# A change to a kernel

A Trainium2 kernel in raw Bass. Each change is traced through the code before it is run; then its result is given, and at the end why.

## The inputs

From the reference program:

~~~python
D_MODEL = 1024
BATCH = 1
SEQ = 512
DEPTH = 2
GRID_W = 64
CTX_LEN = 256
A_GROUPS = 4
A_GROUP_DIM = 128
A_WIDTH = A_GROUPS * A_GROUP_DIM
B_WIDTH = 512
CONV_WIDTH = 31
CONV_PAD = (CONV_WIDTH - 1) // 2
AB_IN = A_WIDTH + 2 * B_WIDTH
AB_MIX = A_WIDTH + B_WIDTH
C_HEADS = 4
C_KV_HEADS = 2
C_GROUP = C_HEADS // C_KV_HEADS
C_HEAD_DIM = 128
C_WIDTH = C_HEADS * C_HEAD_DIM
C_KV_WIDTH = C_KV_HEADS * C_HEAD_DIM
D_HEADS = 4
D_NOPE = 128
D_ROPE = 64
D_V = 128
Q_LORA = 384
KV_LORA = 256
D_WIDTH = D_HEADS * D_V
CD_IN = C_WIDTH + 2 * C_KV_WIDTH + Q_LORA + KV_LORA + D_ROPE
CD_SPLITS = [C_WIDTH, C_WIDTH + C_KV_WIDTH, C_WIDTH + 2 * C_KV_WIDTH,
             C_WIDTH + 2 * C_KV_WIDTH + Q_LORA, C_WIDTH + 2 * C_KV_WIDTH + Q_LORA + KV_LORA]
CD_MIX = C_WIDTH + D_WIDTH
Q_BLOCK = 128
ROPE_THETA = 10000.0
N_GROUPS = 4
EXPERTS_PER_GROUP = 8
N_EXPERTS = N_GROUPS * EXPERTS_PER_GROUP
TOP_K = 2
EXPERT_FF = 512
EXPERT_BLOCK = 128
N_MOD = 6
RMS_EPS = 1e-6
DEPTH_2 = 1
def setup_inputs(seed=0):
    out = dict(first_inputs(seed))
    for name, value in second_inputs(seed + 1).items():
        if name != "x":
            out[name + "_2"] = value
    return out
def setup_inputs(seed=0):
    import zlib
    import numpy as np
    out = dict(_drawn_inputs(seed))
    spreads = {}
    factors = {'ctx': 4.233,
     'norm_mix_g': 3.633,
     'conv_b': 6.257,
     'conv_norm_g': 4.451,
     'q_norm_g': 8.0,
     'k_norm_g': 8.0,
     'cq_norm_g': 8.0,
     'ckv_norm_g': 8.0,
     'w_uq': 2.687,
     'router_grp_b': 5.963,
     'router_exp_b': 7.002,
     'norm_ffn1_2': 2.935,
     'norm_mix_2': 4.056,
     'cmp_pe_k_2': 8.0,
     'cmp_pe_v_2': 3.309,
     's5_a_re_2': 64.0,
     's5_a_im_2': 17.019,
     's5_log_dt_2': 20.285,
     's5_b_re_2': 29.726,
     's5_b_im_2': 32.011,
     's5_c_re_2': 31.025,
     's5_c_im_2': 31.909,
     's5_b_glu_2': 64.0,
     'norm_ffn2_2': 3.22,
     'norm_ple_2': 52.584}
    for name, (base, spread) in spreads.items():
        noise = np.random.default_rng([zlib.crc32(name.encode()), seed]).standard_normal(out[name].shape)
        drawn = base * np.exp(spread * noise) if base else spread * noise
        out[name] = jnp.asarray(drawn.astype(out[name].dtype))
    for name, factor in factors.items():
        out[name] = (out[name] * factor).astype(out[name].dtype)
    return out
~~~

## The kernel

This version passes the check below. Parts that the changes do not touch are left out, as marked.

~~~python
import concourse.bass as bass
from concourse import mybir
from contextlib import ExitStack
import numpy as np
F32 = mybir.dt.float32
U32 = mybir.dt.uint32
ALU = mybir.AluOpType
ACT = mybir.ActivationFunctionType
AX = mybir.AxisListType.X
EPS = 1e-6
NEG = -1e30
VEC = [("mod_b", 96), ("nmix", 16), ("nffn", 16), ("conv_b", 4), ("conv_g", 4), ("conv_w", 124),
       ("q_g", 1), ("k_g", 1), ("cq_g", 3), ("ckv_g", 2), ("fin_g", 8), ("n1", 8), ("nmix2", 8),
# ... lines 14 to 20 stand in the diff
        at[name] = (n, n + w)
        n += w
    return at, n
VCOL, NVEC = columns(VEC)
KCOL, NKON = columns(KON)
class Lane:
    def __init__(self, name, sem, chain):
        self.name, self.sem, self.chain, self.n = name, sem, chain, 0
        self.items, self.seen = [], {}
    def wait(self, *toks):
        for t in toks:
            if t is None:
                continue
            if isinstance(t, list):
                self.wait(*t)
                continue
            s, v = t
            if self.seen.get(id(s), 0) < v:
                self.seen[id(s)] = v
                self.items.append((None, s, v))
    def last(self):
        return (self.sem, self.n) if self.n else None
    def do(self, fn, *toks, chain=None):
        self.wait(*toks)
        if self.chain if chain is None else chain:
            self.wait(self.last())
        self.n += 1
        self.items.append((fn, self.sem, 1))
        return (self.sem, self.n)
    def put(self, fn, *toks):
        self.wait(*toks)
        self.items.append((fn, None, 0))
# ... lines 53 to 70 left out
        self.ap, self.free, self.held = ap, [], False
class Slot:
    def __init__(self, ap):
        self.ap, self.free, self.held = ap, [], False
def build(nc, I, out, upto=99):
# ... lines 76 to 80 left out
    PE = Lane("pe", sem("s_pe"), False)
    V = Lane("dve", sem("s_dve"), True)
    A = Lane("act", sem("s_act"), True)
    G = Lane("pool", sem("s_pool"), True)
    SP = Lane("sp", sem("s_sp"), False)
    compute = [PE, V, A, G]
    rings = {}
    part = [""]
    def dma_token(lane):
        kind = part[0] + ("g" if lane is G else "h")
        if kind not in rings:
            rings[kind] = [[sem(f"{kind}{i}"), 0] for i in range(8 if part[0] else 32)], [0]
        cells, at = rings[kind]
        cell = cells[at[0] % len(cells)]
        at[0] += 1
        if cell[1]:
            lane.wait((cell[0], cell[1]))
        cell[1] += 16
        return cell[0], cell[1]
    def dma(lane, dst, src, *toks):
        lane.wait(*toks)
        s, v = dma_token(lane)
        lane.items.append((lambda e: e.dma_start(dst, src), s, 16))
        return (s, v)
    def gather(dst, src, idx, *toks):
        G.wait(*toks)
# ... lines 107 to 111 left out
    def where(name, flag, tok, body):
        lanes = compute + [SP]
        for x in lanes:
            x.wait(tok, x.last())
        old = [(x.items, dict(x.seen), x.n) for x in lanes]
        for x in lanes:
            x.items = []
        part[0] = name
        body()
        part[0] = ""
        for x, (items, seen, n) in zip(lanes, old):
            if x.items:
                items.append(("if", None, (flag, x.items, x.n - n)))
            x.items, x.seen = items, seen
    xT = sb("xT", 6144)
    hT = sb("hT", 6144)
    NSLOT, SLOT = 6, 4096
# ... lines 129 to 142 left out
    def bank():
        while banks[bnext[0] % 8].held:
            bnext[0] += 1
        b = banks[bnext[0] % 8]
        bnext[0] += 1
        return b
    def slot():
        assert not all(s.held for s in slots)
# ... lines 151 to 154 left out
        s.held = True
        return s
    def take(n):
        i = next(i for i in range(NSLOT - n + 1) if not any(s.held for s in slots[i:i + n]))
        got = slots[i:i + n]
        for s in got:
            s.held = True
        return ring[:, i * SLOT:(i + n) * SLOT], [t for s in got for t in s.free], got
    def give(got, *toks):
        for s in got:
            s.free, s.held = list(toks), False
    class Weights:
        def __init__(self, src, nk, n, rows=None, tok=None):
            self.slot, self.n = slot(), n
            dst = self.slot.ap[:, 0:nk * n]
            if rows is not None:
                self.tok = gather(dst, src, rows, tok, self.slot.free)
            else:
                if len(src.shape) == 3:
                    dst = dst.rearrange("p (k n) -> p k n", k=nk)
                self.tok = dma(SP, dst, src, self.slot.free)
            self.slot.free = []
        def __call__(self, kt, a, b):
            return self.slot.ap[:, kt * self.n + a:kt * self.n + b]
        def done(self, tok):
            self.slot.free, self.slot.held = [tok], False
    top = [0]
    def mark(reset=True):
        toks = [x.last() for x in compute]
        for lane in compute:
            lane.wait(*[t for t in toks if t is not None and t[0] is not lane.sem or lane is not PE])
        if reset:
            top[0] = 0
    def alloc(n):
        a = top[0]
        top[0] += n
        assert top[0] <= NSCR, top[0]
        return scr[:, a:a + n]
    def k(name):
        a, b = KCOL[name]
        return KC[:, a:b]
    def vec(name, i=0, n=1):
        a = VCOL[name][0] + i
        return VC[:, a:a + n]
    def mm(o, l, r, start, stop, *toks, inc=False):
        fn = lambda e: e.matmul(o, l, r, start=start, stop=stop)
        return PE.do(fn, *toks) if inc else PE.put(fn, *toks)
    def tr(o, i, *toks, inc=False):
        n = i.shape[0]
        fn = lambda e: e.transpose(o, i, k("id")[0:n, 0:n])
        return PE.do(fn, *toks) if inc else PE.put(fn, *toks)
    def tt(lane, o, a, b, op, *toks, chain=None):
        return lane.do(lambda e: e.tensor_tensor(o, a, b, op), *toks, chain=chain)
    def ts(lane, o, a, s1, s2, op0, op1, *toks, chain=None):
        if op1 is None:
            return lane.do(lambda e: e.tensor_scalar(o, a, s1, None, op0), *toks, chain=chain)
        return lane.do(lambda e: e.tensor_scalar(o, a, s1, s2, op0, op1), *toks, chain=chain)
    def stt(lane, o, a, s, b, op0, op1, *toks, chain=None):
        return lane.do(lambda e: e.scalar_tensor_tensor(out=o, in0=a, scalar=s, in1=b, op0=op0, op1=op1),
                       *toks, chain=chain)
    def cp(lane, o, a, *toks, chain=None):
        if lane is A:
            return A.do(lambda e: e.activation(o, a, ACT.Copy), *toks, chain=chain)
        return lane.do(lambda e: e.tensor_copy(o, a), *toks, chain=chain)
    def act(o, a, f, *toks, chain=None, **kw):
        return A.do(lambda e: e.activation(o, a, f, **kw), *toks, chain=chain)
    def red(o, a, op, *toks, chain=None):
        return V.do(lambda e: e.tensor_reduce(o, a, AX, op), *toks, chain=chain)
    def recip(o, a, *toks, chain=None):
        return V.do(lambda e: e.reciprocal(o, a), *toks, chain=chain)
    MUL, ADD, SUB, MAX, MIN = ALU.mult, ALU.add, ALU.subtract, ALU.max, ALU.min
    def chunks(T):
        return [(a, min(512, T - a)) for a in range(0, T, 512)]
    def group(terms, sink, N, M=128, first=()):
        b = bank()
        PE.wait(b.free, *first)
        o = b.ap[0:M, 0:N]
        for j, (l, r, w) in enumerate(terms):
            t = mm(o, l, r, j == 0, j == len(terms) - 1, *w, inc=j == len(terms) - 1)
        b.free = [sink(o, t)]
        return t
    def rstd_of(src, nk, T, dim, dst, sq, *toks):
        cs = chunks(T)
        bs = [bank() for _ in cs]
        used = [None, None]
        for b in bs:
            PE.wait(b.free)
        for kt in range(nk):
            s = sq[:, (kt % 2) * T:(kt % 2) * T + T]
            q = act(s, src(kt), ACT.Square, used[kt % 2], *toks, chain=False)
            for (a, n), b in zip(cs, bs):
                t = mm(b.ap[:, 0:n], k("ones"), s[:, a:a + n], kt == 0, kt == nk - 1, q,
                       inc=True)
            used[kt % 2] = t
        for (a, n), b in zip(cs, bs):
# ... lines 250 to 252 left out
            t2 = recip(d, d, r)
# ... lines 254 to 257 left out
    for lane in compute:
        lane.wait(t_k, t_v, t_x)
    t = G.do(lambda e: e.memset(hT[:, 0:1024], 0.0))
    t_fill = [dma(G, yrows[128 * b:128 * b + 128, :], hT[:, 0:1024], t) for b in range(32, 43)]
    X = lambda kt, a=0, n=768: xT[:, kt * 768 + a:kt * 768 + a + n]
    H = lambda kt, a=0, n=768: hT[:, kt * 768 + a:kt * 768 + a + n]
    def modulation(l):
        row = alloc(2048)
        scv = alloc(16)
        t_s = act(scv, vec("cc", 0, 16), ACT.Silu)
        free = [None] * 4
        for u in range(12):
            w = Weights(I["mod_w"][l, u], 8, 512)
            rr = row[0:2, (u % 4) * 512:(u % 4) * 512 + 512]
            def sink(o, t):
                return cp(V, rr, o, t, free[u % 4])
# ... lines 274 to 282 left out
            bias = vec("mod_b", l * 48 + 4 * u, 4)[:, :, None].broadcast_to([128, 4, 2])
# ... lines 284 to 288 left out
    def adaln(l, which, gname, T):
# ... lines 290 to 296 left out
        for kt in range(8):
            for r, (a, n) in enumerate(chunks(T)):
                t = stt(V, H(kt, a, n), X(kt, a, n), AM[:, 2 * kt + r:2 * kt + r + 1], rs[:, a:a + n],
                        MUL, MUL, t, chain=False)
                t2 = act(H(kt, a, n), H(kt, a, n), ACT.Identity, t, chain=False, bias=mod(l, which, kt, r))
        mark()
        return t2
    def fourier_conv():
        T = 768
# ... lines 306 to 313 left out
        sg = [alloc(512), alloc(256)]
        used = [None, None]
# ... lines 316 to 342 left out
        tb, tfree, tslots = take(1)
# ... lines 344 to 363 left out
        wo = [Weights(I["w_out_ab"][u], 8, 512) for u in range(2)]
        A.wait(tfree)
# ... lines 366 to 383 left out
    def moe(l):
        NT = 6 if l == 0 else 4
        T = NT * 128
# ... lines 387 to 389 left out
        rb = alloc(36)
# ... lines 391 to 420 left out
        gm, gi, goh, gt = small(1), small(1), small(4), small(4)
# ... lines 422 to 432 left out
        m1, i1, o1, m2, i2, o2, tmp = small(1), small(1), small(8), small(1), small(1), small(8), small(8)
# ... lines 434 to 453 left out
        cnt, ov, oe, os_ = alloc(32), alloc(32), alloc(32), alloc(32)
# ... lines 455 to 483 left out
        oa, ob = alloc(2 * 128), alloc(2 * 43)
        rtb = bank()
        used = [None, None]
# ... lines 487 to 496 left out
        rtb.free = [V.do(lambda e: e.tensor_copy(rt[:, 0:NB], rtb.ap[:, 0:NB]), used[1], used[0])]
# ... lines 498 to 509 left out
        at = alloc(512)
        yb = hst
        G.wait(all_rows)
# ... lines 513 to 536 left out
        def gate_up(b):
            wg, wu = W[b][0:2]
            def prod(w):
                bb = bank()
                PE.wait(bb.free)
# ... lines 542 to 560 left out
        def down(b):
            wd = W[b][2]
            y = yb[:, (b % 2) * 1024:(b % 2) * 1024 + 1024]
            for q in range(2):
                bb = bank()
                PE.wait(bb.free)
# ... lines 567 to 597 left out
        def further():
            y_free[:] = [[], []]
            blocks(32, NB)
            G.wait(*y_tok[32:])
        blocks(0, 32)
        G.wait(*y_tok)
# ... lines 604 to 606 left out
        for i in range(NT):
# ... lines 608 to 611 left out
            ty = stt(V, y1, y2, w2[:, i, :], y1, MUL, ADD, g2)
            for q in range(2):
                bb = bank()
# ... lines 615 to 617 left out
                for j in range(4):
                    c = 4 * q + j
                    x = X(c, 128 * i, 128)
                    tv = stt(V, x, bb.ap[:, 128 * j:128 * j + 128], mod(l, 5, c, 1 if i >= 4 else 0), x, MUL, ADD,
# ... lines 622 to 625 left out
    def head_norm(ps, t, dst, gain, n, tmp):
# ... lines 627 to 630 left out
        PE.wait(b.free)
        t2 = mm(b.ap[:, 0:n], k("ones"), sq[:, 0:n], True, True, q, inc=True)
        b.free = [ts(V, rs[:, 0:n], b.ap[:, 0:n], 1.0 / 128, EPS, MUL, ADD, t2)]
# ... lines 634 to 636 left out
    def rope_to(x, C, S, rot, tmp, n, *toks):
        b = bank()
        PE.wait(b.free)
        t = mm(b.ap[:, 0:n], rot, x, True, True, *toks, inc=True)
        tt(V, tmp[:, 0:n], b.ap[:, 0:n], S, MUL, t)
        b.free = [V.last()]
        tt(V, x, x, C, MUL)
        return tt(V, x, x, tmp[:, 0:n], ADD)
    def attention():
        T = 768
        big, bfree, bslots = take(2)
        used = [0]
        def more(n):
            a = used[0]
            used[0] += n
            assert used[0] <= 2 * SLOT
            return big[:, a:a + n]
        for lane in compute:
            lane.wait(*bfree)
        qT = [alloc(512) for _ in range(4)]
# ... lines 657 to 661 left out
        tmp = alloc(1024)
        rC, rS, dC, dS = more(512), more(512), more(512), more(512)
        t_rope = [dma(A, d, I["rope"][i]) for i, d in enumerate((rC, rS, dC, dS))]
        V.wait(*t_rope)
# ... lines 666 to 698 left out
        for lane in (V, A):
            lane.wait(t_h)
# ... lines 701 to 710 left out
        A.wait(PE.last())
        t = rstd_of(lambda m: ck[m], 2, T, 256, rs, sq, V.last())
        for m in range(2):
            t_c = stt(V, ck[m], ck[m], vec("ckv_g", m), rs, MUL, MUL)
        hp[0] = 0
        for lane in (V, A):
            lane.wait(t_c, PE.last())
# ... lines 718 to 737 left out
        wo = [Weights(I["w_out_cd"][u], 8, 512) for u in range(2)]
        ready = [V.last(), A.last(), PE.last()]
        for lane in (PE, V, A):
            lane.wait(*ready)
        P = [more(T), alloc(T), alloc(T)]
        PT = [more(T) for _ in range(2)]
        spare = [rS, dC, dS, more(512)]
        oT = [cq[0], cq[1], cq[2], rC] + spare
        st = alloc(24)
        pt_free, p_free = [None, None], [None] * 3
        def scores(n, h, c):
            j = n % 3
            p, s = P[j], st[:, 8 * j:8 * j + 8]
            if h < 4:
                scale = 128.0 ** -0.5
                terms = [(qT[h][:, 128 * c:128 * c + 128], lambda a, w: kT[h // 2][:, a:a + w])]
            else:
                g = h - 4
                scale = 192.0 ** -0.5
                r0 = 64 * (g % 2)
                terms = [(qn[g][:, 128 * c:128 * c + 128], lambda a, w: kn[g][:, a:a + w]),
                         (qr[g // 2][r0:r0 + 64, 128 * c:128 * c + 128], lambda a, w: kr[r0:r0 + 64, a:a + w])]
            bb = []
            for a, w in chunks(T):
                b = bank()
                PE.wait(b.free)
# ... lines 764 to 768 left out
            tm = ts(V, s[:, 2:3], s[:, 0:1], s[:, 1:2], -scale, MAX, MUL)
            for i, (b, a, w, t) in enumerate(bb):
                b.free = [act(p[:, a:a + w], b.ap[:, 0:w], ACT.Exp, tm, p_free[j], chain=False, bias=s[:, 2:3],
                              scale=scale, accum_out=s[:, 3 + i:4 + i])]
            return A.last()
        def normal(n, te):
            j = n % 3
            s = st[:, 8 * j:8 * j + 8]
            tt(V, s[:, 5:6], s[:, 3:4], s[:, 4:5], ADD, te, chain=False)
            tr_ = recip(s[:, 6:7], s[:, 5:6])
            return ts(G, P[j], P[j], s[:, 6:7], None, MUL, None, tr_, chain=False)
        def values(n, h, c, tp):
            p, q, j = P[n % 3], PT[n % 2], n % 2
            evs = []
            for i0 in (0, 4):
                w = min(4, 6 - i0)
                b = bank()
                for i in range(w):
                    t = tr(b.ap[:, 128 * i:128 * i + 128], p[:, 128 * (i0 + i):128 * (i0 + i) + 128], tp, b.free,
                           inc=i == w - 1)
# ... lines 789 to 793 left out
            PE.wait(b.free)
# ... lines 795 to 800 left out
        todo = [(h, c) for h in range(8) for c in range(4)]
# ... lines 802 to 809 left out
        ta = A.last()
# ... lines 811 to 818 left out
    def norm_to(gname, dst):
        sq, rs = alloc(1024), alloc(512)
        t = rstd_of(lambda kt: X(kt, 0, 512), 8, 512, 1024, rs, sq)
        for kt in range(8):
            t2 = stt(V, dst(kt), X(kt, 0, 512), vec(gname, kt), rs, MUL, MUL, t, chain=False)
        mark()
        return t2
    def ffn(name, gname):
        th = norm_to(gname, lambda kt: H(kt, 0, 512))
        sg = [alloc(512), alloc(512)]
        g = alloc(22 * 512)
        n = 0
        used = [None, None]
        for u in range(6):
            w1 = Weights(I[name + "w1"][:, :, 512 * u:min(512 * u + 512, 2816)], 8, min(512, 2816 - 512 * u))
            w3 = Weights(I[name + "w3"][:, :, 512 * u:min(512 * u + 512, 2816)], 8, min(512, 2816 - 512 * u))
            for m in range(4 if u < 5 else 2):
                j = n % 2
                n += 1
                group([(w1(kt, 128 * m, 128 * m + 128), H(kt, 0, 512), (w1.tok, th)) for kt in range(8)],
                      lambda o, t: act(sg[j], o, ACT.Silu, t, used[j], chain=False), 512)
                t1, ta = PE.last(), A.last()
                c = 4 * u + m
                group([(w3(kt, 128 * m, 128 * m + 128), H(kt, 0, 512), (w3.tok, th)) for kt in range(8)],
                      lambda o, t: tt(V, g[:, 512 * c:512 * c + 512], sg[j], o, MUL, t, ta, chain=False), 512)
                used[j] = V.last()
            w1.done(t1)
            w3.done(PE.last())
        tg = V.last()
        acc = [bank() for _ in range(8)]
        for u in range(6):
            nk = 4 if u < 5 else 2
            w2 = Weights(I[name + "w2"][:, 4 * u:4 * u + nk, :], nk, 1024)
            for m in range(8):
                for kt in range(nk):
                    f = 4 * u + kt
                    t = mm(acc[m].ap, w2(kt, 128 * m, 128 * m + 128), g[:, 512 * f:512 * f + 512], f == 0, f == 21,
                           w2.tok, tg, acc[m].free if f == 0 else None, inc=f == 21 or (m == 7 and kt == nk - 1))
                if f == 21:
                    acc[m].free = [stt(V, X(m, 0, 512), acc[m].ap, 0.5, X(m, 0, 512), MUL, ADD, t, chain=False)]
            w2.done(t)
        mark()
    def final_norm(gname, store):
        sq, rs = alloc(1024), alloc(512)
        t = rstd_of(lambda kt: X(kt, 0, 512), 8, 512, 1024, rs, sq)
        for kt in range(8):
            t2 = stt(V, X(kt, 0, 512), X(kt, 0, 512), vec(gname, kt), rs, MUL, MUL, t, chain=False)
# ... lines 866 to 880 stand in the diff
        V.wait(*t_rope)
# ... lines 882 to 899 stand in the diff
            def sink(o, t):
                for br in range(2):
                    for g in range(2):
                        d = vp[:, (br * 4 + i) * 320 + 64 + 128 * g:(br * 4 + i) * 320 + 128 + 128 * g]
                        cp(A, d, o[:, br * 128 + 64 * g:br * 128 + 64 * g + 64], t, z, chain=False)
# ... lines 905 to 928 stand in the diff
                PE.wait(b.free, tw)
                for l in range(32):
                    t = mm(b.ap[:, 0:62], cw[l // 16](l % 16, 128 * m, 128 * m + 128)[r0:r0 + 64, :],
                           kp[r0:r0 + 64, 62 * l:62 * l + 62], l == 0, l == 31, cw[l // 16].tok, inc=l == 31)
                b.free = [act(hid[:, (2 * br + m) * 62:(2 * br + m) * 62 + 62], b.ap[:, 0:62],
                              ACT.Gelu_apprx_tanh, t, chain=False)]
# ... lines 935 to 1036 stand in the diff
        tt(V, th, im, dt, MUL, t)
# ... lines 1038 to 1052 stand in the diff
        tt(V, t1, r, si, MUL)
        tt(V, br_, t0, re, MUL)
        tt(V, t2_, t1, im, MUL)
        tt(V, br_, br_, t2_, ADD)
        tt(V, bi_, t1, re, MUL)
        tt(V, t2_, t0, im, MUL)
        tt(V, bi_, bi_, t2_, SUB)
        tt(V, t0, re, re, MUL)
        tt(V, t1, im, im, MUL)
        tt(V, t0, t0, t1, ADD)
        recip(t0, t0)
        tt(V, br_, br_, t0, MUL)
        tt(V, bi_, bi_, t0, MUL)
        V.do(lambda e: e.memset(er3[:, :, 0:1], 1.0))
        V.do(lambda e: e.memset(ei3[:, :, 0:1], 0.0))
# ... lines 1068 to 1077 stand in the diff
            tt(V, hi_r, hi_r, x, SUB)
            tt(V, hi_i, lo_i, ub, MUL)
            tt(V, x, lo_r, vb, MUL)
            tt(V, hi_i, hi_i, x, ADD)
            tt(V, t0, ur, ur, MUL)
            tt(V, t1, ui, ui, MUL)
            tt(V, ui, ur, ui, MUL)
# ... lines 1085 to 1161 stand in the diff
        sg = [alloc(512), alloc(512)]
        t_p = dma(A, pT.rearrange("p (k t) -> p k t", k=2), I["pT"])
        wp = Weights(I["w_ple"], 2, 1024)
        wg = [Weights(I["w_ple_gate"][u], 8, 512) for u in range(2)]
        used = [None, None]
        for m in range(8):
            w, j = wg[m // 4], m % 2
            group([(w(kt, 128 * (m % 4), 128 * (m % 4) + 128), H(kt, 0, 512), (w.tok, th)) for kt in range(8)],
                  lambda o, t: act(sg[j], o, ACT.Sigmoid, t, used[j], chain=False), 512)
            if m % 4 == 3:
                w.done(PE.last())
            ta = A.last()
            def sink(o, t):
                tt(V, sg[j], sg[j], o, MUL, t, ta)
                return tt(V, X(m, 0, 512), X(m, 0, 512), sg[j], ADD)
            group([(wp(kt, 128 * m, 128 * m + 128), pT[:, 512 * kt:512 * kt + 512], (wp.tok, t_p)) for kt in range(2)],
                  sink, 512)
            used[j] = V.last()
        wp.done(PE.last())
        mark()
# ... lines 1182 to 1187 left out
    for n, step in enumerate(steps[:upto]):
        if n == 1:
            for lane in compute:
                lane.wait(*t_fill)
        step()
        bounds.append([(x.name, x.n) for x in compute])
    t_o = dma(SP, out, xT[:, :].rearrange("p (k t) -> p k t", k=8)[:, :, 0:512], V.last(), A.last(), PE.last())
    SP.wait(*[(s, c) for name in ("g", "h") for s, c in rings[name][0] if c])
    with ctx:
        block = ctx.enter_context(nc.Block())
        block.sync(lambda e: SP.emit(e))
        block.tensor(lambda e: PE.emit(e))
        block.vector(lambda e: V.emit(e))
        block.scalar(lambda e: A.emit(e))
        block.gpsimd(lambda e: G.emit(e))
def constants():
    c = {}
    p = np.arange(128)
    c["id"] = np.eye(128)
    c["ones"] = np.ones((128, 128))
    c["tri"] = (p[:, None] < p[None, :]) * 1.0
    J = np.zeros((128, 128))
    J[p[1::2], p[0::2]] = -1
    J[p[0::2], p[1::2]] = 1
    c["J"] = J
    J2 = np.zeros((128, 128))
    for h in (0, 64):
        for i in range(32):
            J2[h + i + 32, h + i] = -1
            J2[h + i, h + i + 32] = 1
# ... lines 1218 to 1224 stand in the diff
    c["c01"] = np.where(ok, 1.0, 0).reshape(128, 124)
    c["p"] = p[:, None]
    a = 2 * np.pi * (np.outer(p, p) % 128) / 128
    c["dft"] = np.concatenate([np.cos(a), np.sin(a)], 1)
    kon = np.concatenate([c[n] for n, _ in KON], 1).astype(np.float32)
    dft = {}
    for L in (512, 256):
        i = np.arange(L)
        a = 2 * np.pi * (np.outer(i, i) % L) / L
        s = 1 / np.sqrt(L * 128)
        m = np.stack([np.cos(a) * s, -np.sin(a) * s]).reshape(2 * L // 128, 128, L)
        dft[L] = np.ascontiguousarray(m.transpose(1, 0, 2)).astype(np.float32)
    tt = np.arange(512)
    f = lambda x: np.asarray(x, np.float32)
    def axial(dim):
        n = dim // 4
        inv = f(10000.0) ** (-np.arange(n, dtype=np.float32) / f(n))
        ang = np.concatenate([f(tt // 64)[:, None] * inv, f(tt % 64)[:, None] * inv], 1)
        return ang[:, (p % dim) // 2].T
    inv = f(10000.0) ** (-np.arange(32, dtype=np.float32) / f(32))
    a2 = (f(tt)[:, None] * inv)[:, p % 32].T
    rope = []
    for a in (axial(128), axial(64), a2):
        rope += [np.cos(a.astype(np.float64)), np.sin(a.astype(np.float64))]
    return kon, dft, np.stack(rope).astype(np.float32)
def arrays_of(x):
# ... lines 1251 to 1258 left out
    kon, dft, rope = constants()
# ... lines 1260 to 1322 left out
    o["w_glu"] = tiles(x["s5_w_glu_2"][0])
# ... lines 1324 to 1341 left out
~~~

## The check

Each version is built for the chip and then run in the instruction-level simulator with its race detector on. The run must end, and the outputs must be finite and agree with the reference within bounds. A version can fail by a data race, a semaphore race, a deadlock, NaN or inf, wrong values, a read of memory that it has not written, or a refusal by the build. The simulator fills memory that was never written with NaN and refuses most reads of bytes that still belong to an earlier tile. The race detector takes semaphore waits and drains, with what follows from them, as order. Queue order serves between TensorE's matmuls and transposes, except in the row-tile case below; on another engine it does not order a compute instruction's write after an earlier compute instruction's read, whatever the distance. It also counts as data races, when nothing orders them, two engines on one PSUM bank and 32-partition quadrant, reads included; two matmuls from different row tiles of one tiling mode into one bank and quadrant; and two Pool instructions in which different Q7 cores both read or both write the same 16 partitions, the cores being counted from each operand's start partition. A wait on an engine's compute instruction covers its earlier compute instructions. Most reads of SBUF or PSUM bytes last written under another tensor's name are refused, padding included.

## Change 1, to the kernel above

~~~diff
--- before.py
+++ after.py
@@ -14,7 +14,7 @@
        ("n2", 8), ("nple", 8), ("nfin2", 8), ("s5_re", 16), ("s5_im", 16), ("s5_dt", 16),
        ("s5_d", 4), ("b_glu", 4), ("cc", 16), ("pe", 32)]
 KON = [("id", 128), ("ones", 128), ("tri", 128), ("J", 128), ("J2", 128), ("iota", 128), ("tok", 6),
-       ("diag", 128), ("cmask", 124), ("c01", 124), ("p", 1), ("dft", 256)]
+       ("diag", 512), ("cmask", 124), ("c01", 124), ("p", 1), ("dft", 256)]
 def columns(table):
     at, n = {}, 0
     for name, w in table:
@@ -866,15 +866,15 @@
         mark()
     def mixer2():
         th = norm_to("nmix2", lambda kt: H(kt, 0, 512))
-        tmp = alloc(1024)
-        big, bfree, bslots = take(4)
+        tmp = [alloc(512), alloc(512)]
+        big, bfree, bslots = take(3)
         for lane in compute:
             lane.wait(*bfree)
-        used = [0]
+        at = [0]
         def more(n):
-            a = used[0]
-            used[0] += n
-            assert used[0] <= 4 * SLOT, used[0]
+            a = at[0]
+            at[0] += n
+            assert at[0] <= 3 * SLOT, at[0]
             return big[:, a:a + n]
         C, S = more(512), more(512)
         t_rope = [dma(A, d, I["rope"][4 + i]) for i, d in enumerate((C, S))]
@@ -882,18 +882,39 @@
         qT = [more(512) for _ in range(4)]
         kc, vc = more(1024), more(1024)
         ks, kw = more(1024), more(1024)
+        hid, w2s, kcm, vcm = more(4 * 62), more(4 * 128), more(62), more(320)
+        PT = [more(512) for _ in range(4)]
         uT = alloc(4 * 512)
         vp = alloc(2 * 4 * 320)
         gt = alloc(4 * 24)
         oT = [alloc(512) for _ in range(4)]
+        st = alloc(2 * 24)
         z = G.do(lambda e: e.memset(vp, 0.0))
-        for wi, dsts in ((0, qT), (1, [kc[:, 0:512], kc[:, 512:], vc[:, 0:512], vc[:, 512:]]),
-                         (2, [ks[:, 0:512], ks[:, 512:], kw[:, 0:512], kw[:, 512:]]),
-                         (3, [uT[:, 512 * m:512 * m + 512] for m in range(4)])):
+        zz = G.do(lambda e: e.memset(vcm, 0.0))
+        n = [0]
+        def rope(x, t):
+            b, y = bank(), tmp[n[0] % 2]
+            n[0] += 1
+            PE.wait(b.free)
+            t = mm(b.ap, k("J2"), x, True, True, t, inc=True)
+            b.free = [tt(V, y, b.ap, S, MUL, t, chain=False)]
+            tt(V, x, x, C, MUL, chain=False)
+            return tt(V, x, x, y, ADD)
+        late = []
+        for wi, dsts, turn in ((0, qT, 4), (2, [ks[:, 0:512], ks[:, 512:], kw[:, 0:512], kw[:, 512:]], 4),
+                               (1, [kc[:, 0:512], kc[:, 512:], vc[:, 0:512], vc[:, 512:]], 2),
+                               (3, [uT[:, 512 * m:512 * m + 512] for m in range(4)], 0)):
             w = Weights(I["w_in2"][wi], 8, 512)
             for m in range(4):
                 group([(w(kt, 128 * m, 128 * m + 128), H(kt, 0, 512), (w.tok, th)) for kt in range(8)],
                       lambda o, t: cp(A, dsts[m], o, t, chain=False), 512)
+                ta = A.last()
+                if late:
+                    t_rp = rope(*late.pop())
+                if m < turn:
+                    late.append((dsts[m], ta))
+                elif wi == 1:
+                    t_vc = ta
             w.done(PE.last())
         w = Weights(I["w_in2v"], 8, 280)
         for i in range(4):
@@ -905,24 +926,21 @@
                 return act(gt[:, 24 * i:24 * i + 24], o[:, 256:280], ACT.Sigmoid, t, chain=False)
             group([(H(kt, 128 * i, 128), w(kt, 0, 280), (w.tok,)) for kt in range(8)], sink, 280)
         w.done(PE.last())
-        for d in qT + [kc[:, 0:512], kc[:, 512:], ks[:, 0:512], ks[:, 512:], kw[:, 0:512], kw[:, 512:]]:
-            t_rp = rope_to(d, C, S, k("J2"), tmp, 512, A.last(), V.last())
-        hid = more(4 * 62)
+        t_proj = [PE.last(), A.last()]
         pe_ = VC[:, VCOL["pe"][0]:VCOL["pe"][1]]
+        t_w2 = dma(A, w2s.rearrange("p (a n) -> p a n", a=4), I["cmp_w2"])
         cw = Weights(I["cmp_w1"][0], 16, 256), Weights(I["cmp_w1"][1], 16, 256)
-        w2s = more(4 * 128)
-        t_w2 = dma(A, w2s.rearrange("p (a n) -> p a n", a=4), I["cmp_w2"])
         kp = hT[:, 0:32 * 62]
         kp4 = kp.rearrange("p (l g c) -> p l g c", g=2, c=31)
         tw = None
-        V.wait(PE.last())
-        for br, src in ((0, kc), (1, vc)):
+        V.wait(*t_proj)
+        for br, src in ((1, vc), (0, kc)):
             r0 = 64 * br
             for l in range(32):
                 o = kp4[r0:r0 + 64, l, :, :]
                 i_ = src[r0:r0 + 64, :].rearrange("p (g t) -> p g t", g=2)[:, :, l:l + 481:16]
-                tw = ts(V, o, i_, pe_[r0:r0 + 64, l:l + 1], None, ADD, None, t_rp, A.last(), chain=False)
-        for br in range(2):
+                tw = ts(V, o, i_, pe_[r0:r0 + 64, l:l + 1], None, ADD, None, t_rp if br == 0 else t_vc, chain=False)
+        for br in (1, 0):
             r0 = 64 * br
             for m in range(2):
                 b = bank()
@@ -935,102 +953,124 @@
         for w in cw:
             w.done(PE.last())
         th2 = A.last()
-        kcm = more(62)
-        vcm = more(320)
-        zz = G.do(lambda e: e.memset(vcm, 0.0))
         group([(w2s[:, 128 * m:128 * m + 128], hid[:, m * 62:m * 62 + 62], (th2, t_w2)) for m in range(2)],
               lambda o, t: cp(A, kcm, o, t, chain=False), 62)
         for g in range(2):
             group([(hid[:, (2 + m) * 62 + 31 * g:(2 + m) * 62 + 31 * g + 31], w2s[:, 256 + 128 * m:256 + 128 * m + 64],
                     (th2, t_w2)) for m in range(2)],
                   lambda o, t: cp(A, vcm[0:31, 64 + 128 * g:128 + 128 * g], o, t, zz, chain=False), 64, 31)
-        for lane in (PE, V, A):
-            lane.wait(V.last(), A.last(), PE.last())
-        NP = 3
-        P = [more(512) for _ in range(NP)]
-        PT = [more(512) for _ in range(NP)]
-        st = more(8 * NP)
-        p_free, pt_free = [None] * NP, [None] * NP
-        cnt = [0]
-        def scores(h, c, br):
-            j = cnt[0] % NP
-            cnt[0] += 1
-            g, r0 = h // 4, 64 * (h % 2)
-            q = qT[h // 2][r0:r0 + 64, 128 * c:128 * c + 128]
+        tk = [A.last(), t_rp, PE.last()]
+        PE.wait(*tk)
+        A.wait(PE.last())
+        s5 = s5_parts(uT, t_proj)
+        V.wait(PE.last())
+        P = [hT[:, 512 * j:512 * j + 512] for j in range(12)]
+        p_free, pt_free = [[], []], [None] * 4
+        np_ = [0]
+        def part(x, n):
+            t, c = n // 4, n % 4
+            h, br = 2 * t + x // 3, x % 3
             N = 31 if br == 0 else 128 * (c + 1)
-            key = (kcm[r0:r0 + 64, 31 * g:31 * g + 31] if br == 0 else
-                   (ks, kw)[br - 1][r0:r0 + 64, 512 * g:512 * g + N])
-            p, s = P[j][:, 0:N], st[:, 8 * j:8 * j + 8]
-            b = bank()
-            t = mm(b.ap[:, 0:N], q, key, True, True, b.free, inc=True)
-            if br == 0:
-                t2 = stt(V, p, b.ap[:, 0:N], 0.125, k("cmask")[:, 31 * c:31 * c + 31], MUL, ADD, t, p_free[j],
-                         chain=False)
-            else:
-                if c:
-                    ts(V, p[:, 0:N - 128], b.ap[:, 0:N - 128], 0.125, None, MUL, None, t, p_free[j], chain=False)
-                t2 = stt(V, p[:, N - 128:N], b.ap[:, N - 128:N], 0.125, k("diag"), MUL, ADD, t, p_free[j],
-                         chain=False)
-            b.free = [t2]
-            red(s[:, 0:1], p, MAX)
-            tm = ts(V, s[:, 1:2], s[:, 0:1], -1.0, None, MUL, None)
-            if br == 0:
-                te = act(p, p, ACT.Exp, tm, chain=False, bias=s[:, 1:2])
-                tt(V, p, p, k("c01")[:, 31 * c:31 * c + 31], MUL, te)
-                red(s[:, 2:3], p, ADD)
-            else:
-                te = act(p, p, ACT.Exp, tm, chain=False, bias=s[:, 1:2], accum_out=s[:, 2:3])
-            ts(V, s[:, 3:4], s[:, 2:3], 1e-30, None, MAX, None, te)
-            recip(s[:, 4:5], s[:, 3:4])
-            tp = ts(V, p, p, s[:, 4:5], gt[:, 24 * c + 3 * h + br:24 * c + 3 * h + br + 1], MUL, MUL)
-            return h, c, br, j, N, tp
-        out_bank = {}
-        def values(h, c, br, j, N, tp):
-            g = h // 4
-            nk = 1 if br == 0 else c + 1
-            K = 31 if br == 0 else 128
-            b = bank()
-            for i in range(nk):
-                t = tr(b.ap[0:K, 128 * i:128 * i + 128], P[j][:, 128 * i:128 * i + K], tp, b.free, inc=i == nk - 1)
-            p_free[j] = t
-            te = cp(A, PT[j][0:K, 0:128 * nk], b.ap[0:K, 0:128 * nk], t, pt_free[j], chain=False)
-            b.free = [te]
-            first, last = h % 2 == 0 and br == 0, h % 2 == 1 and br == 2
-            if first:
-                out_bank[0] = bank()
-                out_bank[0].held = True
-                PE.wait(out_bank[0].free)
-            o = out_bank[0]
-            v0 = 64 + 128 * g if h % 2 == 0 else 128 * g
-            for i in range(nk):
-                v = vcm[0:31, v0:v0 + 128] if br == 0 else vp[:, ((br - 1) * 4 + i) * 320 + v0:((br - 1) * 4 + i) * 320 + v0 + 128]
-                t = mm(o.ap[:, 0:128], v, PT[j][0:K, 128 * i:128 * i + 128], first and i == 0, last and i == nk - 1,
-                       te, inc=i == nk - 1)
-            pt_free[j] = t
-            if last:
-                o.held = False
-                o.free = [cp(A, oT[h // 2][:, 128 * c:128 * c + 128], o.ap[:, 0:128], t, chain=False)]
-        todo = [(h0 + h, c, br) for h0 in range(0, 8, 2) for c in range(4) for h in range(2) for br in range(3)]
-        queue = []
-        for x in todo:
-            queue.append(scores(*x))
-            if len(queue) == 3:
-                values(*queue.pop(0))
-        while queue:
-            values(*queue.pop(0))
+            return h, br, c, N, P[6 * (n % 2) + x][:, 0:N], h // 4, 64 * (h % 2)
+        def scores(n):
+            s = st[:, 24 * (n % 2):24 * (n % 2) + 24]
+            tes = []
+            for x in range(6):
+                h, br, c, N, p, g, r0 = part(x, n)
+                q = qT[h // 2][r0:r0 + 64, 128 * c:128 * c + 128]
+                key = (kcm[r0:r0 + 64, 31 * g:31 * g + 31] if br == 0 else
+                       (ks, kw)[br - 1][r0:r0 + 64, 512 * g:512 * g + N])
+                mask = k("cmask")[:, 31 * c:31 * c + 31] if br == 0 else k("diag")[:, 512 - N:512]
+                b = bank()
+                t = mm(b.ap[:, 0:N], q, key, True, True, b.free, inc=True)
+                b.free = [V.do(lambda e, p=p, b=b, mask=mask, N=N, x=x: e.tensor_tensor_reduce(
+                    out=p, in0=b.ap[:, 0:N], in1=mask, scale=-0.125, scalar=1e30, op0=ADD, op1=MIN,
+                    accum_out=s[:, x:x + 1]), t, p_free[n % 2], chain=False)]
+                te = act(p, p, ACT.Exp, b.free, chain=False, bias=s[:, x:x + 1], scale=-1.0,
+                         **({"accum_out": s[:, 6 + x:7 + x]} if br else {}))
+                tes.append(te)
+            return tes
+        def normal(n, tes):
+            s = st[:, 24 * (n % 2):24 * (n % 2) + 24]
+            for x in (0, 3):
+                h, br, c, N, p, g, r0 = part(x, n)
+                V.do(lambda e, p=p, x=x, c=c: e.tensor_tensor_reduce(
+                    out=p, in0=p, in1=k("c01")[:, 31 * c:31 * c + 31], scale=1.0, scalar=0.0, op0=MUL, op1=ADD,
+                    accum_out=s[:, 6 + x:7 + x]), tes[x], chain=False)
+            ts(V, s[:, 12:18], s[:, 6:12], 1e-30, None, MAX, None, *tes)
+            t = recip(s[:, 18:24], s[:, 12:18])
+            out = []
+            for x in range(6):
+                h, br, c, N, p, g, r0 = part(x, n)
+                out.append(ts(G, p, p, s[:, 18 + x:19 + x], gt[:, 24 * c + 3 * h + br:24 * c + 3 * h + br + 1], MUL,
+                              MUL, t, chain=False))
+            return out
+        def values(n, tps):
+            ob = bank()
+            ob.held = True
+            PE.wait(ob.free)
+            for x in range(6):
+                h, br, c, N, p, g, r0 = part(x, n)
+                nk = 1 if br == 0 else c + 1
+                K = 31 if br == 0 else 128
+                j = np_[0] % 4
+                np_[0] += 1
+                b = bank()
+                for i in range(nk):
+                    t = tr(b.ap[0:K, 128 * i:128 * i + 128], p[:, 128 * i:128 * i + K], tps[x], b.free, inc=i == nk - 1)
+                te = cp(A, PT[j][0:K, 0:128 * nk], b.ap[0:K, 0:128 * nk], t, pt_free[j], chain=False)
+                b.free = [te]
+                v0 = 64 + 128 * g if h % 2 == 0 else 128 * g
+                for i in range(nk):
+                    a = ((br - 1) * 4 + i) * 320 + v0
+                    v = vcm[0:31, v0:v0 + 128] if br == 0 else vp[:, a:a + 128]
+                    t2 = mm(ob.ap[:, 0:128], v, PT[j][0:K, 128 * i:128 * i + 128], x == 0 and i == 0,
+                            x == 5 and i == nk - 1, te, inc=i == nk - 1)
+                pt_free[j] = t2
+            p_free[n % 2] = [t]
+            ob.held = False
+            ob.free = [cp(A, oT[h // 2][:, 128 * c:128 * c + 128], ob.ap[:, 0:128], t2, chain=False)]
+        tes, tps = {}, {}
+        for n in range(18):
+            if n >= 2:
+                values(n - 2, tps[n - 2])
+            if n < 16:
+                tes[n] = scores(n)
+            next(s5)
+            if 1 <= n <= 16:
+                tps[n - 1] = normal(n - 1, tes[n - 1])
+        y, t_y, finish = next(s5)
         mark(False)
         give(bslots, PE.last(), V.last(), A.last(), G.last())
-        s5(uT, oT)
-    def s5(uT, oT):
-        alloc_base = top[0]
-        big, bfree, bslots = take(4)
-        for lane in compute:
-            lane.wait(*bfree)
-        Er, Ei = big[:, 0:8192], big[:, 8192:16384]
+        wgl = Weights(I["w_glu"], 4, 512)
+        wo = [Weights(I["w_out2"][u], 8, 512) for u in range(2)]
+        sg = hT[:, 0:2048]
+        for m in range(4):
+            g_ = sg[:, 512 * m:512 * m + 512]
+            group([(wgl(kt, 128 * m, 128 * m + 128), y[kt], (wgl.tok, t_y)) for kt in range(4)],
+                  lambda o, t: act(g_, o, ACT.Sigmoid, t, chain=False, bias=vec("b_glu", m)), 512)
+            t_m = tt(V, g_, g_, y[m], MUL, A.last(), chain=False)
+        wgl.done(PE.last())
+        finish(PE.last(), V.last())
+        mix = oT + [sg[:, 512 * m:512 * m + 512] for m in range(4)]
+        for m in range(8):
+            w = wo[m // 4]
+            t = group([(w(kt, 128 * (m % 4), 128 * (m % 4) + 128), mix[kt], (w.tok, t_m)) for kt in range(8)],
+                      lambda o, t: tt(V, X(m, 0, 512), o, X(m, 0, 512), ADD, t, chain=False), 512)
+            if m % 4 == 3:
+                w.done(t)
+        mark()
+    def s5_parts(uT, t_u):
+        big, bfree, bslots = take(2)
+        E, CC = big[:, 0:4096], big[:, 4096:8192]
+        Er, Ei = E[:, 0:2048], E[:, 2048:4096]
         er3, ei3 = (e.rearrange("p (i t) -> p i t", i=16) for e in (Er, Ei))
-        s = [alloc(16) for _ in range(12)]
-        dt, r, th, co, si, br_, bi_, t0, t1, t2_, ur, ui = s
+        s = [alloc(16) for _ in range(14)]
+        dt, r, th, co, si, br_, bi_, t0, t1, t2_, ur, ui, zr0, zi0 = s
         re, im = vec("s5_re", 0, 16), vec("s5_im", 0, 16)
+        buf = [alloc(512) for _ in range(6)]
+        V.wait(*bfree)
+        A.wait(*bfree)
         t = act(dt, vec("s5_dt", 0, 16), ACT.Exp)
         tt(V, r, re, dt, MUL, t)
         t = act(r, r, ACT.Exp, V.last())
@@ -1038,15 +1078,13 @@
         MAGIC = 12582912.0
         ts(V, t0, th, float(np.float32(1 / (2 * np.pi))), MAGIC, MUL, ADD)
         ts(V, t0, t0, MAGIC, None, SUB, None)
-        c1 = float(np.float32(6.28125))
-        c2 = 2029.0 / 2 ** 20
-        c3 = float(2 * np.pi - c1 - c2)
-        for c in (c1, c2, c3):
+        c1, c2 = 6.28125, 2029.0 / 2 ** 20
+        for c in (c1, c2, float(2 * np.pi - c1 - c2)):
             stt(V, th, t0, -c, th, MUL, ADD)
         ts(V, th, th, 3.1415925, -3.1415925, MIN, MAX)
         stt(V, t1, th, -1.0, th, MUL, MAX)
         ts(V, t1, t1, -1.0, float(np.float32(np.pi / 2)), MUL, ADD)
-        a1 = act(si, th, ACT.Sin, V.last())
+        act(si, th, ACT.Sin, V.last())
         a2 = act(co, t1, ACT.Sin, V.last())
         tt(V, t0, r, co, MUL, a2)
         ts(V, t0, t0, 1.0, None, SUB, None)
@@ -1068,10 +1106,9 @@
         cp(V, ur, co)
         cp(V, ui, si)
         n = 1
-        sc_ = hT[:, 0:4096]
-        while n < 512:
+        while n < 128:
             ub, vb = (u[:, :, None].broadcast_to([128, 16, n]) for u in (ur, ui))
-            x = sc_[:, 0:16 * n].rearrange("p (i t) -> p i t", i=16)
+            x = CC[:, 0:16 * n].rearrange("p (i t) -> p i t", i=16)
             lo_r, lo_i, hi_r, hi_i = er3[:, :, 0:n], ei3[:, :, 0:n], er3[:, :, n:2 * n], ei3[:, :, n:2 * n]
             tt(V, hi_r, lo_r, ub, MUL)
             tt(V, x, lo_i, vb, MUL)
@@ -1085,77 +1122,96 @@
             ts(V, ui, ui, 2.0, None, MUL, None)
             tt(V, ur, t0, t1, SUB)
             n *= 2
-        mark(False)
         wc = Weights(I["s5_c"], 2, 2048)
         cre, cim = wc(0, 0, 2048), wc(1, 0, 2048)
-        Cp, Cn = hT[:, 0:2048], hT[:, 2048:4096]
-        Cm = alloc(2048)
-        v3 = lambda a: a.rearrange("p (i o) -> p i o", i=16)
-        bb = lambda a: a[:, :, None].broadcast_to([128, 16, 128])
-        tt(V, v3(Cp), v3(cre), bb(br_), MUL, wc.tok)
-        tt(V, v3(Cm), v3(cim), bb(bi_), MUL)
-        tt(V, Cp, Cp, Cm, SUB)
-        tt(V, v3(Cn), v3(cre), bb(bi_), MUL)
-        tt(V, v3(Cm), v3(cim), bb(br_), MUL)
-        stt(V, Cn, Cn, -1.0, Cm, MUL, SUB)
-        t_c = ts(V, Cm, Cp, -1.0, None, MUL, None)
+        Cp, Cn = CC[:, 0:2048], CC[:, 2048:4096]
+        v3 = lambda a: a.rearrange("p (i o) -> p i o", o=128)
+        for i in range(4):
+            q = slice(512 * i, 512 * i + 512)
+            bb = lambda a: a[:, 4 * i:4 * i + 4, None].broadcast_to([128, 4, 128])
+            tt(V, v3(Cp[:, q]), v3(cre[:, q]), bb(br_), MUL, wc.tok)
+            tt(V, v3(buf[0]), v3(cim[:, q]), bb(bi_), MUL)
+            tt(V, Cp[:, q], Cp[:, q], buf[0], SUB)
+            tt(V, v3(Cn[:, q]), v3(cre[:, q]), bb(bi_), MUL)
+            tt(V, v3(buf[0]), v3(cim[:, q]), bb(br_), MUL)
+            t_c = stt(V, Cn[:, q], Cn[:, q], -1.0, buf[0], MUL, SUB)
         wc.done(t_c)
         wb = Weights(I["s5_b"], 2, 2048)
-        wgl = Weights(I["w_glu"], 4, 512)
-        buf = [hT[:, 4096 + 512 * j:4608 + 512 * j] for j in range(4)] + [alloc(512) for _ in range(2)]
-        y = [alloc(512) for _ in range(4)]
-        p_free = [None] * 6
-        for q in range(4):
+        p_free = []
+        drive = {}
+        def inputs(n):
+            q, c = n % 4, n // 4
+            b1, b2 = bank(), bank()
+            b1.held = b2.held = True
+            for j, b in enumerate((b1, b2)):
+                PE.wait(b.free, *t_u)
+                for ii in range(4):
+                    i = 4 * q + ii
+                    t = mm(b.ap[:, 128 * ii:128 * ii + 128], wb(j, 128 * i, 128 * i + 128),
+                           uT[:, 512 * q + 128 * c:512 * q + 128 * c + 128], True, True, wb.tok, inc=ii == 3)
+            drive[n] = b1, b2, t
+        inputs(0)
+        y = [uT[:, 512 * q:512 * q + 512] for q in range(4)]
+        late = []
+        def output(n, yb, t):
+            q, c = n % 4, n // 4
+            yy = y[q][:, 128 * c:128 * c + 128]
+            yb.held = False
+            yb.free = [stt(V, yy, yy, vec("s5_d", q), yb.ap[:, 0:128], MUL, ADD, t, chain=False)]
+        for n in range(16):
+            q, c = n % 4, n // 4
+            er, ei = Er[:, 512 * q:512 * q + 512], Ei[:, 512 * q:512 * q + 512]
+            b1, b2, t = drive.pop(n)
+            tt(V, buf[0], er, b1.ap, MUL, t, *p_free, chain=False)
+            tt(V, buf[2], er, b2.ap, MUL, chain=False)
+            tt(V, buf[1], ei, b2.ap, MUL, chain=False)
+            tt(V, buf[3], ei, b1.ap, MUL, chain=False)
+            b1.held = b2.held = False
+            b1.free = b2.free = [V.last()]
+            if late:
+                output(*late.pop())
+            if n < 15:
+                inputs(n + 1)
+            tt(V, buf[0], buf[0], buf[1], ADD)
+            tt(V, buf[2], buf[2], buf[3], SUB, chain=False)
+            for ii in range(4):
+                i = 4 * q + ii
+                rb = r[:, i:i + 1].broadcast_to([128, 128])
+                for z0, w, o in ((zr0, buf[0], buf[4]), (zi0, buf[2], buf[5])):
+                    first = 0.0 if c == 0 else z0[:, i:i + 1]
+                    V.do(lambda e, rb=rb, w=w[:, 128 * ii:128 * ii + 128], o=o[:, 128 * ii:128 * ii + 128], f=first:
+                         e.tensor_tensor_scan(o, rb, w, f, MUL, ADD), chain=ii == 0)
+            t_s = V.last()
+            pr = [tt(V, buf[0], er, buf[4], MUL, t_s, chain=False),
+                  stt(V, buf[1], ei, -1.0, buf[5], MUL, MUL, t_s, chain=False),
+                  tt(V, buf[2], er, buf[5], MUL, chain=False), tt(V, buf[3], ei, buf[4], MUL, chain=False)]
+            if c < 3:
+                g = slice(4 * q, 4 * q + 4)
+                zr, zi = buf[4][:, 127:512:128], buf[5][:, 127:512:128]
+                tt(V, t0[:, g], ur[:, g], zr, MUL, chain=False)
+                tt(V, t1[:, g], ui[:, g], zi, MUL, chain=False)
+                tt(V, t2_[:, g], ur[:, g], zi, MUL, chain=False)
+                tt(V, dt[:, g], ui[:, g], zr, MUL, chain=False)
+                tt(V, zr0[:, g], t0[:, g], t1[:, g], SUB)
+                tt(V, zi0[:, g], t2_[:, g], dt[:, g], ADD, chain=False)
+            yield
             yb = bank()
             yb.held = True
             PE.wait(yb.free)
             for ii in range(4):
                 i = 4 * q + ii
-                er, ei = Er[:, 512 * i:512 * i + 512], Ei[:, 512 * i:512 * i + 512]
-                u = uT[:, 512 * q:512 * q + 512]
-                bre, bim = bank(), bank()
-                ta = mm(bre.ap, wb(0, 128 * i, 128 * i + 128), u, True, True, wb.tok, bre.free, inc=True)
-                tb = mm(bim.ap, wb(1, 128 * i, 128 * i + 128), u, True, True, bim.free, inc=True)
-                f = list(p_free)
-                tt(V, buf[0], er, bre.ap, MUL, ta, *f)
-                tt(V, buf[1], ei, bim.ap, MUL, tb)
-                tt(V, buf[2], er, bim.ap, MUL)
-                tt(V, buf[3], ei, bre.ap, MUL)
-                bre.free = bim.free = [V.last()]
-                tt(V, buf[0], buf[0], buf[1], ADD)
-                tt(V, buf[2], buf[2], buf[3], SUB)
-                rb = r[:, i:i + 1].broadcast_to([128, 512])
-                V.do(lambda e, rb=rb: e.tensor_tensor_scan(buf[4], rb, buf[0], 0.0, MUL, ADD))
-                V.do(lambda e, rb=rb: e.tensor_tensor_scan(buf[5], rb, buf[2], 0.0, MUL, ADD))
-                pr = [tt(V, buf[0], er, buf[4], MUL), tt(V, buf[1], ei, buf[5], MUL),
-                      tt(V, buf[2], er, buf[5], MUL), tt(V, buf[3], ei, buf[4], MUL)]
-                for j, cw in enumerate((Cp, Cm, Cn, Cn)):
-                    p_free[j] = mm(yb.ap, cw[:, 128 * i:128 * i + 128], buf[j], ii == 0 and j == 0, ii == 3 and j == 3,
-                                   pr[j], t_c, inc=True)
-            yb.held = False
-            yb.free = [stt(V, y[q], uT[:, 512 * q:512 * q + 512], vec("s5_d", q), yb.ap, MUL, ADD, p_free[3])]
-            act(y[q], y[q], ACT.Gelu_apprx_tanh, V.last())
+                for j, cw in enumerate((Cp, Cp, Cn, Cn)):
+                    t = mm(yb.ap[:, 0:128], cw[:, 128 * i:128 * i + 128], buf[j][:, 128 * ii:128 * ii + 128],
+                           ii == 0 and j == 0, ii == 3 and j == 3, pr[3], t_c, inc=ii == 3 and j == 3)
+            p_free = [t]
+            late.append((n, yb, t))
         wb.done(PE.last())
-        ty = A.last()
-        mark(False)
-        sg = buf[0]
-        for m in range(4):
-            def sink(o, t):
-                return act(sg, o, ACT.Sigmoid, t, V.last(), bias=vec("b_glu", m))
-            group([(wgl(kt, 128 * m, 128 * m + 128), y[kt], (wgl.tok, ty)) for kt in range(4)], sink, 512)
-            tt(V, buf[1 + m], sg, y[m], MUL, A.last())
-        wgl.done(PE.last())
-        mix = oT + [buf[1], buf[2], buf[3], buf[4]]
-        wo = [Weights(I["w_out2"][u], 8, 512) for u in range(2)]
-        tv = [V.last(), A.last()]
-        for m in range(8):
-            w = wo[m // 4]
-            t = group([(w(kt, 128 * (m % 4), 128 * (m % 4) + 128), mix[kt], (w.tok, tv)) for kt in range(8)],
-                      lambda o, t: tt(V, X(m, 0, 512), o, X(m, 0, 512), ADD, t, chain=False), 512)
-            if m % 4 == 3:
-                w.done(t)
-        mark()
-        give(bslots, PE.last(), V.last(), A.last())
+        output(*late.pop())
+        yield
+        for q in range(4):
+            t_y = act(y[q], y[q], ACT.Gelu_apprx_tanh, V.last(), chain=False)
+        yield
+        yield y, t_y, lambda *t: give(bslots, *t)
     def ple():
         th = norm_to("nple", lambda kt: H(kt, 0, 512))
         pT = alloc(1024)
@@ -1218,7 +1274,7 @@
     c["J2"] = J2
     c["iota"] = np.tile(p[None, :], (128, 1))
     c["tok"] = p[:, None] + 128 * np.arange(6)[None, :]
-    c["diag"] = np.where(p[None, :] <= p[:, None], 0, NEG)
+    c["diag"] = np.concatenate([np.zeros((128, 384)), np.where(p[None, :] <= p[:, None], 0, NEG)], 1)
     t = p[:, None, None] + 128 * np.arange(4)[None, :, None]
     ok = 16 * np.arange(31)[None, None, :] + 31 <= t
     c["cmask"] = np.where(ok, 0, NEG).reshape(128, 124)
~~~

### Trace

1. Hunks in order.
 - KON: `diag` goes from 128 to 512 columns, and `constants()` builds 384 zero columns followed by the triangle.
 - mixer2 head: `tmp` becomes two 512 buffers, `take(4)` becomes `take(3)`, and hid, w2s, kcm, vcm and PT move early into `big`.
 - Projections: order wi 0, 2, 1, 3, with `rope` one group late.
 - Compression: `kp` is filled br 1 then br 0, with waits `t_proj`, `t_vc`, `t_rp`.
 - Attention: `scores`/`normal`/`values` in rounds of six, P in `hT`, the final scaling moved to Pool.
 - s5: a generator with a 128-step table, chunked scan and carried state `zr0`, `zi0`; y lives in `uT`.
 - The output tail moves into mixer2.

2. Space. `big` uses 1024+2048+2048+2048+248+512+62+320+2048 = 10358 of 12288. Scratch is 1024+2048+2560+96+2048+48, then 14·16=224 and 6·512=3072, giving 11120; `ffn` already allocates 1024+11264=12288 under the same assert. KC grows by 1536 bytes per partition. NSCR and some other tensors are in left-out lines, so the whole SBUF total cannot be formed.

3. Does the weight ring run out? `take(3)` holds 0-2. `cw` takes two of 3-5 and releases them. The generator body starts at the first `next(s5)`; its `take(2)` gets 3 and 4. `wc` gets slot 5, `wc.done(t_c)` frees it, and `wb` must get slot 5 again. After `give(bslots...)` slots 0-2 are free, and `wgl` plus two `wo` fit. The assert in `slot()` never fires.

4. Rope. `late` after wi=0 m=0 holds qT[0]; it is roped after m=1's group. wi=1 appends m=0,1; at m=2 the pop ropes kc's second half and sets `t_vc`, then m=3 sets it again. `t_rp` is thus the last rope. The matmul waits `ta`; the y product waits that matmul, so the following `x*C` cannot overwrite x under PE. Is `tmp[n%2]` rewritten while rope n-2 still reads it? Rope n-1's final ADD chains on `V.last()`, which covers ADD n-2, and rope n comes after that wait. That reuse is ordered.

5. `kp` overwrites `hT`: `V.wait(*t_proj)` includes the last PE projection. br 1 reads vc after `t_vc`, br 0 reads kc after `t_rp`. PE waits `tw`, the last of all fills. P then overwrites `hT` after `V.wait(PE.last())`. `vp` and `vcm` zeros by Pool reach PE through A's writes, which waited `z`, `zz`, and `PE.wait(*tk)`.

6. Scores arithmetic: p = -0.125·(s+mask), accumulated with MIN from 1e30. A masked entry is 1.25e29, under 1e30. Exp takes -p plus the minimum, so the argument is at most 0. A fully masked compressed row gives 1s, which `c01` zeroes; the sum 0 is lifted to 1e-30 and the result is 0. `diag[512-N:512]` for N=128 is the triangle and for N=512 is everything. One input is PSUM, one SBUF, which the Trainium skill's PSUM page permits for VectorE.
 The lambdas bind p, b, mask, N, x; `s` is local to each call.

7. Reuse at parity n%2. `scores(2)` runs after `values(0)` and waits `p_free[0]`, the last transpose of round 0. PE had waited all six Pool tokens by then, and those waited `recip`, which waited every exp. So p and columns 0-5 and 18-23 of st are free. Could A's `accum_out` into columns 6-11 hit `normal(0)`'s read? The exp waits a V instruction issued after `normal(0)`, and a wait covers earlier ones. `normal(2)`'s unchained write to column 6 waits `tes[x]`, hence the same chain. Columns 12-17 are chained.

8. Pool scaling: `gt` was written by A before the exps, so Pool's wait on `recip` reaches it. Operands are SBUF, all start at partition 0, so Q7 cores keep their own partitions. Each x is a separate p.

9. Values. `tps[n-2]` is set at trip n-1; the last, `tps[15]`, at n=16, is used at n=17. PT rotates by 4 and waits `pt_free`. `ob` accumulates from x=0, i=0 to x=5's last; held, so no other group clears its bits. The K=31 and K=128 matmuls into it are of different tile heights, not two row tiles of one mode. The score matmuls at r0=0 and 64 take separate banks. Held at most: drive pair and `ob`, or the pair and `yb`; `bank()` always finds one.

10. Generator count: 16 loop yields, one after the last output, one after Gelu: 18, matching `range(18)`; the 19th `next` returns y.

11. Chunk mathematics. The doubling stops at n=128, filling E_0..E_127 and leaving ur+i·ui at angle 128θ. With z0=r·init+w0 and E_0=1, init must be E_128·z_127, which is exactly `ur*zr-ui*zi`, `ur*zi+ui*zr`. `buf[1]` carries the minus sign, replacing `Cm`. The layout 512·q+128·ii matches er, b1 and the strided end columns 127:512:128.

12. s5 hazards. At n=0, `tt(V, buf[0], er, b1.ap, MUL, t, *p_free, chain=False)` follows the read of `buf[0]` by the last `stt` into Cn, with `p_free` empty. V queue order does not help here. Is it ordered otherwise? `wb` can only take slot 5 (step 3), whose free list is [t_c]; SP waits it, PE waits `wb.tok`, and V waits PE's `t`. That closes it.
 Later trips wait `p_free`, the final y matmul. ADD is chained, so the SUB after it sees buf[2] and buf[3]. The first scan chains on SUB; the products wait `t_s`. The carry SUB is chained, covering t2_ and dt for the following ADD; zr0's earlier reader scans lie before `t_s`. Next trip's ADD chain covers t0..dt and buf[4], buf[5] reads.

13. y in `uT`: `output(n)` writes chunk (q,c) after V waited that chunk's drive matmul; inputs(n+1) reads another chunk. Gelu waits `V.last()`, PE waits `t_y`. In the tail, `mark(False)` orders sg over P, and `finish` gets PE and V after all CC readers.

14. New operands: `tensor_tensor_reduce` with scale and initial value is new; the printed code and the Trainium skill do not state its build rules, and nothing shown contradicts its use. The scan's [128,1] initial value is a pointer scalar starting at partition 0.

15. No fault found. The riskiest access is V's rewrite of `buf[0]` at n=0, closed by `wc.done(t_c)` together with the single free slot taken by `wb`. What remains open is the unseen SBUF total and the new reduce instruction. The forecast is a pass.

Verdict before the run: it passes the check (chance of passing: 83 in 100).

### Result

The version passed the check.

## Why change 1 passed

A near version failed with a data race:

~~~text
RaceCondition: Serialization hazard (Pool instruction with Q7 core 4 writing SBUF partitions 64-79 then Pool instruction with Q7 core 0 writing SBUF partitions 64-79): the earlier instruction is Pool instruction #210 and engine Pool is only synchronized with Pool instructions through #209 when the current instruction issues; two Q7 cores both reading, or both writing, the same 16 SBUF partitions at the same time can corrupt data and hang the Pool engine (seen on trn2 hardware). Make the Pool engine wait for the earlier instruction's completion before it issues the current one.
Earlier instruction:
[cut]
~~~

From that version to this one:

~~~diff
--- before.py
+++ after.py
@@ -934,5 +934,5 @@
         kp4 = kp.rearrange("p (l g c) -> p l g c", g=2, c=31)
         tw = None
-        G.wait(*t_proj)
+        V.wait(*t_proj)
         for br, src in ((1, vc), (0, kc)):
             r0 = 64 * br
@@ -940,5 +940,5 @@
                 o = kp4[r0:r0 + 64, l, :, :]
                 i_ = src[r0:r0 + 64, :].rearrange("p (g t) -> p g t", g=2)[:, :, l:l + 481:16]
-                tw = ts(G, o, i_, pe_[r0:r0 + 64, l:l + 1], None, ADD, None, t_rp if br == 0 else t_vc, chain=False)
+                tw = ts(V, o, i_, pe_[r0:r0 + 64, l:l + 1], None, ADD, None, t_rp if br == 0 else t_vc, chain=False)
         for br in (1, 0):
             r0 = 64 * br
~~~

The delicate place is the fill of `kp`. The `br` 1 pass works on `kp4[64:128, ...]` and `src[64:128, :]`, the `br` 0 pass on partitions 0-63, all with `chain=False`. In the near version these `ts` calls ran on lane `G`. By the check's stated rule, cores are counted from each operand's start partition, so an instruction starting at partition 64 has core 0 on partitions 64-79, which belong to core 4 in an instruction starting at partition 0.

The message names core 4 writing 64-79, then core 0 writing 64-79: the earlier Pool write started at 0, the later at 64, and Pool #210 was not waited for. The later one is a `br` 1 fill, since the fills are all that the diff moves off Pool and only the `br` 1 pass starts at 64. The printed pair is cut, so #210 is only likely the 128-partition memset `zz` of `vcm` (after `z` of `vp`). The buffers differ; the rule goes by partitions.

Here `V.wait(*t_proj)` and `tw = ts(V, o, i_, ...)` put the fill on VectorE, which has no such cores. The Pool instructions left in `mixer2`, the two memsets and the unchained scalings in `normal`, all start at partition 0, so each core keeps its own 16 partitions.

On V, `t_proj`, `t_vc` and `t_rp` order the fill after its producers, and PE waits `tw`.

On a chip. No chip run of this version is shown, and a pass in the simulator leaves that open.

The trace in hindsight. The forecast was right. Step 8 decided it for Pool: scalings start at partition 0; step 5 covered the fill's data waits, but never asked which engine may write at `r0`=64.
Step 12 says of the n=0 write that "V queue order does not help here"; its closing through `wc.done(t_c)` is real, yet the chained `stt` also follows chained readers of `buf[0]`, and only that last read needs it.
Step 9's claim that `bank()` "always finds one" holds: at most three are held of eight.
Recounted: 10358 of 12288, 11120 and 18 yields agree.
The run settles the unseen space total and that `tensor_tensor_reduce` builds. Step 2 rightly formed no SBUF total, since that rests on left-out lines.

To carry over. When elementwise work on a partition slice such as 64-127 is placed on Pool, compare its operands' start partitions with those of the preceding Pool instructions, and look for a wait between them even where the buffers differ.
